# A change to a kernel

A Trainium2 kernel in Tile for eight cores. Each change is traced through the code before it is run; then its result is given, and at the end why.

## The inputs

From the reference program:

~~~python
D_MODEL = 2048
BATCH = 1
SEQ = 512
DEPTH = 1
HEAD_DIM = 128
MIX_WIDTH = D_MODEL
A_HEADS = MIX_WIDTH // (2 * HEAD_DIM)
B_HEADS = MIX_WIDTH // (2 * HEAD_DIM)
A_WIDTH = A_HEADS * HEAD_DIM
B_WIDTH = B_HEADS * HEAD_DIM
DIFF_DIM = HEAD_DIM // 2
IN_WIDTH = 3 * A_WIDTH + 3 * B_WIDTH
DILATED_CONFIGS = ((128, 1), (512, 4), (2048, 16))
ROPE_THETA = 500000.0
ROPE_FRACTION = 4
D_FF = ((-(-8 * D_MODEL // 3) + 255) // 256) * 256
Q_BLOCK = 128
RMS_EPS = 1e-6
SUBLN_EPS = 1e-5
NEG_INF = -1e30
kernel_name = 'hybrid_dilated_diff_attn_encoder_block'
_drawn_inputs = setup_float32
def setup_float32(seed: int = 0) -> dict:
    key = jax.random.key(0)
    ks = jax.random.split(key, 11)
    f32 = jnp.float32
    def dense(k, shape):
        return jax.random.normal(k, shape, f32) * (shape[-2] ** -0.5)
    def gain(k, shape):
        return 1.0 + 0.02 * jax.random.normal(k, shape, f32)
    return {
        'x': jax.random.normal(ks[0], (BATCH, SEQ, D_MODEL), f32),
        'norm_attn': gain(ks[1], (DEPTH, D_MODEL)),
        'w_in': dense(ks[2], (DEPTH, D_MODEL, IN_WIDTH)),
        'lambda_qk': 0.1 * jax.random.normal(ks[3], (DEPTH, 4, DIFF_DIM), f32),
        'subln': gain(ks[4], (DEPTH, 2 * DIFF_DIM)),
        'w_out': dense(ks[5], (DEPTH, MIX_WIDTH, D_MODEL)),
        'norm_ffn': gain(ks[6], (DEPTH, D_MODEL)),
        'w_gate': dense(ks[7], (DEPTH, D_MODEL, D_FF)),
        'w_up': dense(ks[8], (DEPTH, D_MODEL, D_FF)),
        'w_down': dense(ks[9], (DEPTH, D_FF, D_MODEL)),
        'norm_final': gain(ks[10], (D_MODEL,)),
    }
def setup_float32(seed=0):
    import zlib
    import numpy as np
    out = dict(_drawn_inputs(seed))
    spreads = {}
    factors = {'norm_attn': 2.67,
     'lambda_qk': 8.0,
     'subln': 5.097,
     'norm_ffn': 4.218,
     'norm_final': 2.864}
    for name, (base, spread) in spreads.items():
        noise = np.random.default_rng([zlib.crc32(name.encode()), seed]).standard_normal(out[name].shape)
        drawn = base * np.exp(spread * noise) if base else spread * noise
        out[name] = __import__('jax').numpy.asarray(drawn.astype(out[name].dtype))
    for name, factor in factors.items():
        out[name] = (out[name] * factor).astype(out[name].dtype)
    return out
def setup_inputs():
    return {k: jnp.asarray(v).astype(jnp.bfloat16) for k, v in setup_float32(0).items()}
~~~

## The kernel

This version passes the check below. Lines that stand in the diff are not repeated here, as marked.

~~~python
import numpy as np
import ml_dtypes
import concourse.bass as bass
from concourse import mybir
from concourse.kernels.custom_comms.mesh import tile_mesh_einops_device
from contextlib import ExitStack
BF = mybir.dt.bfloat16
F32 = mybir.dt.float32
F16 = mybir.dt.float16
U16 = mybir.dt.uint16
ALU = mybir.AluOpType
ACT = mybir.ActivationFunctionType
AX = mybir.AxisListType
ENG = mybir.EngineType
G8 = [list(range(8))]
CORES = ("core_a", "core_b", "hbm")
# ... lines 17 to 22 stand in the diff
        "w_out": (None, None, CORES),
        "norm_ffn": (None, CORES),
        "w_gate": (None, None, CORES),
        "w_up": (None, None, CORES),
        "w_down": (None, None, CORES),
        "norm_final": (CORES,),
    }
def _tables():
    def rope(width, comps):
        rot = width // 4
        inv = 500000.0 ** (-np.arange(0, rot, 2, dtype=np.float32) / rot)
        ang = np.arange(S, dtype=np.float32)[:, None] * inv[None, :].astype(np.float32)
        c, s = np.cos(ang).T, np.sin(ang).T
        r2 = rot // 2
        cos = np.ones((128, S), np.float32)
        sin = np.zeros((128, S), np.float32)
        perm = np.zeros((128, 128), np.float32)
        for k in range(comps):
            b = k * width
            cos[b : b + r2], cos[b + r2 : b + rot] = c, c
            sin[b : b + r2], sin[b + r2 : b + rot] = s, -s
            for i in range(r2):
                perm[b + r2 + i, b + i] = 1.0
                perm[b + i, b + r2 + i] = 1.0
        f = float(width) ** -0.25
# ... lines 48 to 62 stand in the diff
    out = outs[0]
    rope_np, perm_np, logc_np = _tables()
    ident_d = nc.inline_tensor(np.eye(128).astype(ml_dtypes.bfloat16), name="ident_tab")
    rope_d = nc.inline_tensor(rope_np, name="rope_tab")
    perm_d = nc.inline_tensor(perm_np, name="perm_tab")
    logc_d = nc.inline_tensor(logc_np, name="logc_tab")
    pid = nc.sync.partition_id()
    x = ins["x"][0]
    w_in = ins["w_in"][0]
    def after(ins_, dep):
        tc.add_manual_dep(
            ins_.ins,
            dep.ins.name,
            mybir.DependencyInfo(mybir.DependencyClass.Sync, mybir.DependencyReason.DATA),
            reason="pace",
        )
# ... lines 79 to 157 stand in the diff
        ones = pool.tile([128, 128], F32, name="ones")
        nc.vector.memset(ones[:], 1.0)
        ones16 = pool.tile([128, 128], F16, name="ones16")
        nc.vector.memset(ones16[:], 1.0)
        onesb = pool.tile([128, 1], BF, name="onesb")
        nc.vector.memset(onesb[:], 1.0)
        nc.scalar.preload_act_table_set("natural_log_exp_and_others")
        def rsqrt(ss, n, eps, name):
            t = pool.tile(list(ss.shape), F32, name=name + "_m", tag=name + "_m", bufs=2)
            nc.scalar.activation(t[:], ss, ACT.Ln, scale=1.0 / n, bias=eps)
# ... lines 168 to 175 stand in the diff
        hT = qp.tile([128, NK, S], F16, name="hT")
        def make_h(k):
# ... lines 178 to 184 stand in the diff
                nc.scalar.activation(hT[:, k, :], src, ACT.Copy, scale=gaf[:, k : k + 1])
        accq = pst([128, S], F32, "accqB", "acc")
        acck = pst([128, S], F32, "acckB", "acc")
        accv = pst([128, NT, 128], F32, "accvB", "acc")
        def mm_v(acc, w, k):
            for t in range(NT):
                nc.tensor.matmul(
                    acc[:, t, :],
                    hT[:, k, t * 128 : (t + 1) * 128],
                    w[:, k, 2, :],
                    start=k == 0 and t == 0,
# ... lines 196 to 242 stand in the diff
                cost, f = filler.pop(0)
# ... lines 244 to 272 stand in the diff
                if k == 0:
                    accA[2] = pst([128, NT, 128], F32, "accA2", "acc")
# ... lines 275 to 281 stand in the diff
                if head == 1 and j == 0 and r == 0:
                    wo[h] = pst([128, 2, 256], F32, f"wo{h}", "acc")
                return nc.tensor.matmul(
                    wo[h][:, j, :],
                    wo_sb[:, head * 8 + r, j * 128 : (j + 1) * 128],
                    yall[head][h][:, r, :],
                    start=head == 1 and j == 0 and r == 0,
                    stop=head == 0 and j == 1 and r == 7,
                    skip_group_check=True,
                )
            return f
        for i in range(2):
            for k in range(NK):
                filler.append((0.263, mk_qk(i, k)))
        for k in range(NK):
            filler.append((0.263, mk_v(k)))
# ... lines 298 to 453 stand in the diff
                nc.vector.scalar_tensor_tensor(
# ... lines 455 to 466 stand in the diff
                        sp[:, tt : tt + 1],
                        sqT[h][:, j, tt * 128 : (tt + 1) * 128],
                        onesb[:],
                        start=tt == 0 and j == 0,
# ... lines 471 to 481 stand in the diff
            for tt in range(2):
# ... lines 483 to 510 stand in the diff
                mine = fp.tile([128, 512 if c < 2 else 384], BF, name="mine", tag=f"mine{c}", bufs=2)
                for i in range(2):
                    if c == 2 and i == 1:
                        gm = gu(h, 2, 128, "acc", "gm")
# ... lines 515 to 524 stand in the diff
                    nc.scalar.activation(sg[0:n], g1[0:n], ACT.Silu)
                    u1 = fp.tile([128, 256], BF, name="u1", tag="u1", bufs=2)
                    nc.vector.tensor_tensor(u1[0:n], u, rbu, ALU.mult)
                    if n == 128:
                        nc.vector.tensor_tensor(mine[:, i * 256 : i * 256 + 256], sg[:], u1[:], ALU.mult)
                    else:
                        for o in range(2):
                            nc.vector.tensor_tensor(
                                mine[o * 64 : o * 64 + 64, 256:384],
                                sg[0:64, o * 128 : o * 128 + 128],
                                u1[0:64, o * 128 : o * 128 + 128],
# ... lines 536 to 562 stand in the diff
                for xx in (x1hi, x1lo):
                    for j in range(2):
                        nc.tensor.matmul(
                            po[tt][:, j * 128 : (j + 1) * 128],
                            xx[:, j, t * 128 : (t + 1) * 128],
                            ident[:],
                            start=False,
                            stop=False,
                            skip_group_check=True,
                        )
                for i in range(5):
# ... lines 574 to 580 stand in the diff
                            stop=i == 4 and r == 7,
                            skip_group_check=True,
                        )
                finish(t, po[tt])
~~~

## The check

Each version is built for the chip and then run in the instruction-level simulator with its race detector on. The run must end, and the outputs must be finite and agree with the reference within bounds. A version can fail by a data race, a semaphore race, a deadlock, NaN or inf, wrong values, a read of memory that it has not written, or a refusal by the build. The simulator fills memory that was never written with NaN and refuses most reads of bytes that still belong to an earlier tile. Tile gives a tile its slot at its first write; tiles of one tag take their slots in the order in which the code first writes them, while other ready work may be reordered; a deadlock over slots is found when the kernel is built.

## Change 1, to the kernel above

~~~diff
--- before.py
+++ after.py
@@ -17,6 +17,7 @@
 S, D, HD, FF = 512, 2048, 128, 704
 NT = S // 128
 NK = D // 128
+TOE = 2 * S - 128
 XS = 16.0
 def input_shard_spec():
     return {
@@ -48,15 +49,13 @@
         return cos * f, sin * f, perm
     ca, sa, pa = rope(128, 1)
     cb, sb, pb = rope(64, 2)
-    i = np.arange(S)
-    dist = np.abs(i[:, None] - i[None, :])
+    dist = np.abs(np.arange(128)[:, None] - np.arange(TOE)[None, :] + (TOE - S))
     cnt = (dist <= 64).astype(np.float64)
     cnt += (dist % 4 == 0) & (dist <= 256)
     cnt += dist % 16 == 0
     logc = np.where(cnt > 0, np.log(np.maximum(cnt, 1)), -1e30).astype(np.float32)
     rope_t = np.stack([ca, sa, cb, sb], 1).astype(np.float16)
     perm = np.stack([pa, pb, np.eye(128)], 1).astype(np.float16)
-    logc = logc.reshape(NT, 128, S).transpose(1, 0, 2).copy()
     return rope_t, perm, logc
 def kernel(tc, ins, outs):
     nc = tc.nc
@@ -79,79 +78,94 @@
     with ExitStack() as es:
         pool = es.enter_context(tc.sbuf_pool(name="pers", bufs=1))
         ps = es.enter_context(tc.psum_pool(name="ps", bufs=1))
-        BUFS = {"acc": 4, "s": 2, "m": 2}
+        BUFS = {"acc": 4, "s": 2}
+        SPLIT = {"pt": 2, "oy": 4}
+        banks = {k: ps.tile([128, 512], F32, name=k) for k in SPLIT}
+        turn = dict.fromkeys(SPLIT, 0)
         def pst(shape, dt, name, tag):
-            return ps.tile(shape, dt, name=name, tag=tag, bufs=BUFS[tag])
+            n = int(np.prod(shape[1:]))
+            if tag in SPLIT:
+                full = banks[tag][:] if dt == F32 else banks[tag][:].bitcast(dt)
+                w = 2048 // mybir.dt.size(dt) // SPLIT[tag]
+                at = turn[tag] * w
+                turn[tag] = (turn[tag] + 1) % SPLIT[tag]
+            else:
+                full = ps.tile([128, 2048 // mybir.dt.size(dt)], dt, name=name, tag=tag, bufs=BUFS[tag])
+                at = 0
+            t = full[0 : shape[0], at : at + n]
+            return t.rearrange("p (a b) -> p a b", a=shape[1]) if len(shape) == 3 else t
         qkv_es = ExitStack()
         qp = qkv_es.enter_context(tc.sbuf_pool(name="qkv", bufs=1))
-        es.enter_context(tc.manual_schedule(engines={ENG.PE, ENG.SP}))
+        es.enter_context(tc.manual_schedule(engines={ENG.PE, ENG.SP, ENG.Activation, ENG.DVE}))
         ident = pool.tile([128, 128], BF, name="ident")
-        nc.sync.dma_start(out=ident[:], in_=ident_d[:, :])
         xc = [qp.tile([128, NT, 256], BF, name="xc", tag="xc", bufs=4) for _ in range(8)]
         xsrc = x.rearrange("(t p) (c d) -> c p t d", p=128, c=8)
         wB = qp.tile([128, NK, 3, 128], BF, name="wB")
         wA = qp.tile([128, NK, 3, 128], BF, name="wA")
-        wv = w_in.rearrange("(c k p) (i h e) -> c p k i h e", c=8, k=2, p=128, i=6, h=8)
-        def load_w(c, k, dst, i0, i1, e0):
+        wv = w_in.rearrange("(k p) (i h e) -> k p i h e", p=128, i=6, h=8)
+        def load_w(k, dst, i0):
             nc.sync.dma_start(
-                out=dst[:, 2 * c + k, e0 : e0 + i1 - i0, :],
-                in_=wv[c, :, k, i0:i1, bass.ds(pid, 1), :].rearrange("p i h e -> p (i h) e"),
+                out=dst[:, k, :, :],
+                in_=wv[k, :, i0 : i0 + 3, bass.ds(pid, 1), :].rearrange("p i h e -> p (i h) e"),
             )
         nc.sync.dma_start(out=xc[0][:], in_=xsrc[0])
+        nc.scalar.dma_start(out=ident[:], in_=ident_d[:, :])
         gn = pool.tile([18, 128], BF, name="gn")
         nc.scalar.dma_start(out=gn[0:16, :], in_=ins["norm_attn"][0].rearrange("(k p) -> k p", p=128))
         nc.scalar.dma_start(out=gn[16:18, :], in_=ins["norm_ffn"][0].rearrange("(k p) -> k p", p=128))
         xs = pool.tile([128, NT, 256], BF, name="xs")
+        rope_t = qp.tile([128, 4, S], F16, name="rope_t")
+        perm = pool.tile([128, 3, 128], F16, name="perm")
+        lamt = pool.tile([128, 4, 64], BF, name="lamt")
+        subg = pool.tile([128, 128], BF, name="subg")
+        gfin = pool.tile([128, 256], BF, name="gfin")
+        logc = qp.tile([128, TOE], F32, name="logc")
+        wo_sb = qp.tile([128, 16, 256], BF, name="wo_sb")
         for c in range(8):
-            for k in range(2):
-                load_w(c, k, wB, 3, 6, 0)
+            load_w(2 * c, wB, 3)
+            load_w(2 * c + 1, wB, 3)
             if c < 7:
                 nc.sync.dma_start(out=xc[c + 1][:], in_=xsrc[c + 1])
             if c == 0:
                 nc.sync.dma_start(
-                    out=xs[:], in_=x.rearrange("(t p) (c d) -> p t c d", p=128, c=8)[:, :, bass.ds(pid, 1), :].rearrange("p t c d -> p (t c) d")
+                    out=xs[:],
+                    in_=x.rearrange("(t p) (c d) -> p t c d", p=128, c=8)[:, :, bass.ds(pid, 1), :].rearrange(
+                        "p t c d -> p (t c) d"
+                    ),
                 )
-        rope_t = qp.tile([128, 4, S], F16, name="rope_t")
-        nc.sync.dma_start(out=rope_t[:], in_=rope_d[:, :, :])
-        perm = pool.tile([128, 3, 128], F16, name="perm")
-        nc.sync.dma_start(out=perm[:], in_=perm_d[:, :, :])
-        lamt = pool.tile([128, 4, 64], BF, name="lamt")
-        nc.sync.dma_start(out=lamt[:], in_=ins["lambda_qk"][0].partition_broadcast(128))
-        subg = pool.tile([128, 128], BF, name="subg")
-        nc.sync.dma_start(out=subg[:], in_=ins["subln"][0].partition_broadcast(128))
-        for i0, i1 in ((0, 2), (2, 3)):
-            for c in range(8):
-                for k in range(2):
-                    load_w(c, k, wA, i0, i1, i0)
-        gfin = pool.tile([128, 256], BF, name="gfin")
+            if c == 5:
+                nc.sync.dma_start(out=rope_t[:], in_=rope_d[:, :, :])
+                nc.sync.dma_start(out=perm[:], in_=perm_d[:, :, :])
+                nc.sync.dma_start(out=lamt[:], in_=ins["lambda_qk"][0].partition_broadcast(128))
+                nc.sync.dma_start(out=subg[:], in_=ins["subln"][0].partition_broadcast(128))
+        for k in range(NK):
+            load_w(k, wA, 0)
+        nc.sync.dma_start(out=logc[:], in_=logc_d[:, :])
         nc.sync.dma_start(out=gfin[:], in_=ins["norm_final"][:].partition_broadcast(128))
-        logc = qp.tile([128, NT, S], F32, name="logc")
-        for h in range(2):
-            nc.sync.dma_start(out=logc[:, 2 * h : 2 * h + 2, :], in_=logc_d[:, 2 * h : 2 * h + 2, :])
-        wo_sb = pool.tile([128, 16, 256], BF, name="wo_sb")
-        for h in (1, 0):
-            nc.sync.dma_start(
-                out=wo_sb[:, 8 * h : 8 * h + 8, :],
-                in_=ins["w_out"][0][1024 * h : 1024 * (h + 1), :].rearrange("(k p) c -> p k c", p=128),
-            )
+        paced = []
+        def load(dst, src):
+            d = nc.sync.dma_start(out=dst, in_=src)
+            if len(paced) >= 3:
+                after(d, paced[-3])
+            paced.append(d)
+        wos = ins["w_out"][0].rearrange("(k p) c -> p k c", p=128)
+        for k in (8, 12, 0, 4):
+            load(wo_sb[:, k : k + 4, :], wos[:, k : k + 4, :])
         wgu_src = {n: ins[n][0].rearrange("(k p) c -> p k c", p=128) for n in ("w_gate", "w_up")}
         wgu = [pool.tile([128, NK, 512], BF, name=f"wgu{c}") for c in range(2)]
         wgu.append(pool.tile([128, NK, 384], BF, name="wgu2"))
         def load_gu(c):
-            r = []
             if c < 2:
-                for n, at in (("w_gate", 0), ("w_up", 256)):
-                    for k in (0, 8):
-                        r.append(nc.sync.dma_start(
-                            out=wgu[c][:, k : k + 8, at : at + 256], in_=wgu_src[n][:, k : k + 8, 256 * c : 256 * c + 256]
-                        ))
+                parts = (("w_gate", 256 * c, 256 * c + 256, 0), ("w_up", 256 * c, 256 * c + 256, 256))
             else:
-                for n, c0, c1, at in (("w_gate", 512, 704, 0), ("w_up", 640, 704, 192), ("w_up", 512, 640, 256)):
-                    for k in (0, 8):
-                        r.append(nc.sync.dma_start(
-                            out=wgu[2][:, k : k + 8, at : at + c1 - c0], in_=wgu_src[n][:, k : k + 8, c0:c1]
-                        ))
-            return r
+                parts = (("w_gate", 512, 704, 0), ("w_up", 640, 704, 192), ("w_up", 512, 640, 256))
+            for n, c0, c1, at in parts:
+                for k in range(0, NK, 4):
+                    load(wgu[c][:, k : k + 4, at : at + c1 - c0], wgu_src[n][:, k : k + 4, c0:c1])
+        load_gu(0)
+        load_gu(1)
+        warm = pool.tile([128, 128], BF, name="warm")
+        nc.vector.memset(warm[:], 0.0)
         epst = pool.tile([128, 2], F32, name="epst")
         nc.vector.memset(epst[:, 0:1], 1e-6)
         nc.vector.memset(epst[:, 1:2], 1e-6 / XS**2)
@@ -168,8 +182,8 @@
             r = pool.tile(list(ss.shape), F32, name=name, tag=name, bufs=2)
             nc.scalar.activation(r[:], t[:], ACT.Exp, scale=-0.5)
             return r
-        gps = pst([128, 18], BF, "gps", "m")
-        nc.tensor.transpose(gps[:], gn[:], ident[0:18, 0:18])
+        gps = pst([128, 18], BF, "gps", "oy")
+        nc.tensor.transpose(gps, gn[:], ident[0:18, 0:18])
         gaf = pool.tile([128, 18], F32, name="gaf")
         nc.vector.tensor_scalar(gaf[:, 0:16], gps[:, 0:16], 1.0 / XS, None, ALU.mult)
         nc.vector.tensor_copy(gaf[:, 16:18], gps[:, 16:18])
@@ -178,7 +192,7 @@
             pt = pst([128, NT, 128], BF, f"xT{k}", "s")
             for t in range(NT):
                 nc.tensor.transpose(pt[:, t, :], xc[k // 2][:, t, (k % 2) * 128 : (k % 2) * 128 + 128], ident[:])
-            src = pt[:].rearrange("p t c -> p (t c)")
+            src = pt.rearrange("p t c -> p (t c)")
             if k % 2 == 0:
                 nc.vector.tensor_scalar(hT[:, k, :], src, gaf[:, k : k + 1], None, ALU.mult)
             else:
@@ -196,47 +210,53 @@
                     stop=k == NK - 1 and t == NT - 1,
                     skip_group_check=True,
                 )
+        ssx = pool.tile([128, NT], F32, name="ssx")
+        sqj = pool.tile([128, 256], BF, name="sqj", bufs=2)
+        ssall = pool.tile([128, 8, NT], F32, name="ssall")
+        ss1 = pool.tile([128, NT], F32, name="ss1")
+        rbc1 = qp.tile([128, S], F16, name="rbc1")
+        dg1 = qp.tile([128, NT, 128], F16, name="dg1")
+        tabs = qp.tile([128, 4, S], F16, name="tabs")
+        lsum = pool.tile([128, 2], F32, name="lsum")
+        ljunk = pool.tile([128, 64], F32, name="ljunk")
+        lexp = pool.tile([128, 2], F32, name="lexp")
+        nlam = pool.tile([128, 1], F32, name="nlam")
+        subgf = pool.tile([128, 128], F32, name="subgf")
+        def mk_tab(i):
+            nc.vector.tensor_tensor(tabs[:, i, :], rope_t[:, i, :], rbc1[:], ALU.mult)
         make_h(0)
         make_h(1)
-        ssx = pool.tile([128, NT], F32, name="ssx")
-        sqj = pool.tile([128, 256], BF, name="sqj", bufs=2)
-        last = None
         for k in range(NK):
-            nc.tensor.matmul(accq[:], wB[:, k, 0, :], hT[:, k, :], start=k == 0, stop=k == NK - 1)
-            nc.tensor.matmul(acck[:], wB[:, k, 1, :], hT[:, k, :], start=k == 0, stop=k == NK - 1)
+            nc.tensor.matmul(accq, wB[:, k, 0, :], hT[:, k, :], start=k == 0, stop=k == NK - 1)
+            nc.tensor.matmul(acck, wB[:, k, 1, :], hT[:, k, :], start=k == 0, stop=k == NK - 1)
             mm_v(accv, wB, k)
             if k + 2 < NK:
                 make_h(k + 2)
-            if k in (2, 3, 4, 5):
-                t = k - 2
-                nc.scalar.activation(sqj[:], xs[:, t, :], ACT.Square, accum_out=ssx[:, t : t + 1])
-        ssall = pool.tile([128, 8, NT], F32, name="ssall")
-        tile_mesh_einops_device(tc, ssall[:], ssx[:], repeat="R p t -> S p R t", replica_groups=G8)
-        ss1 = pool.tile([128, NT], F32, name="ss1")
-        nc.vector.tensor_reduce(ss1[:], ssall[:].rearrange("p r t -> p t r"), AX.X, ALU.add)
-        rs1 = rsqrt(ss1[:], D * XS**2, epst[:, 1:2], "rs1")
-        rbc1 = qp.tile([128, S], F16, name="rbc1")
-        dg1 = qp.tile([128, NT, 128], F16, name="dg1")
-        for t in range(NT):
-            nc.vector.tensor_scalar(dg1[:, t, :], perm[:, 2, :], rs1[:, t : t + 1], None, ALU.mult)
-        rb_ps = pst([128, S], F32, "rb_ps", "m")
-        nc.tensor.matmul(rb_ps[:], ones16[:], dg1[:].rearrange("p t j -> p (t j)"), start=True, stop=True)
-        nc.scalar.copy(rbc1[:], rb_ps[:])
-        tabs = qp.tile([128, 4, S], F16, name="tabs")
-        for i in (2, 3, 0, 1):
-            nc.vector.tensor_tensor(tabs[:, i, :], rope_t[:, i, :], rbc1[:], ALU.mult)
-        lsum = pool.tile([128, 2], F32, name="lsum")
-        ljunk = pool.tile([128, 64], F32, name="ljunk")
-        for i in range(2):
-            nc.vector.tensor_tensor_reduce(
-                ljunk[:], lamt[:, 2 * i, :], lamt[:, 2 * i + 1, :], 1.0, 0.0, ALU.mult, ALU.add, lsum[:, i : i + 1]
-            )
-        lexp = pool.tile([128, 2], F32, name="lexp")
-        nc.scalar.activation(lexp[:], lsum[:], ACT.Exp)
-        nlam = pool.tile([128, 1], F32, name="nlam")
-        nc.vector.scalar_tensor_tensor(nlam[:], lexp[:, 1:2], -0.2, lexp[:, 0:1], ALU.add, ALU.subtract)
-        subgf = pool.tile([128, 128], F32, name="subgf")
-        nc.vector.tensor_scalar(subgf[:], subg[:], 0.8, None, ALU.mult)
+            if k in (2, 3):
+                for t in (2 * k - 4, 2 * k - 3):
+                    nc.scalar.activation(sqj[:], xs[:, t, :], ACT.Square, accum_out=ssx[:, t : t + 1])
+            if k == 3:
+                tile_mesh_einops_device(tc, ssall[:], ssx[:], repeat="R p t -> S p R t", replica_groups=G8)
+            if k == 10:
+                nc.vector.tensor_reduce(ss1[:], ssall[:].rearrange("p r t -> p t r"), AX.X, ALU.add)
+                rs1 = rsqrt(ss1[:], D * XS**2, epst[:, 1:2], "rs1")
+                for t in range(NT):
+                    nc.vector.tensor_scalar(dg1[:, t, :], perm[:, 2, :], rs1[:, t : t + 1], None, ALU.mult)
+            if k == 12:
+                rb_ps = pst([128, S], F32, "rb_ps", "s")
+                nc.tensor.matmul(rb_ps, ones16[:], dg1[:].rearrange("p t j -> p (t j)"), start=True, stop=True)
+                nc.scalar.copy(rbc1[:], rb_ps)
+            if k == 13:
+                mk_tab(2)
+                mk_tab(3)
+            if k == 15:
+                for i in range(2):
+                    nc.vector.tensor_tensor_reduce(
+                        ljunk[:], lamt[:, 2 * i, :], lamt[:, 2 * i + 1, :], 1.0, 0.0, ALU.mult, ALU.add, lsum[:, i : i + 1]
+                    )
+                nc.scalar.activation(lexp[:], lsum[:], ACT.Exp)
+                nc.vector.scalar_tensor_tensor(nlam[:], lexp[:, 1:2], -0.2, lexp[:, 0:1], ALU.add, ALU.subtract)
+                nc.vector.tensor_scalar(subgf[:], subg[:], 0.8, None, ALU.mult)
         filler = []
         def fill(us):
             while filler and us > 0:
@@ -244,29 +264,31 @@
                 f()
                 us -= cost
         v = {h: qp.tile([128, NT, 128], BF, name=f"v{h}") for h in (0, 1)}
-        def evac_v(acc, h):
-            for t in range(NT):
+        def evac_v(acc, h, ts):
+            for t in ts:
                 nc.scalar.activation(v[h][:, t, :], acc[:, t, :], ACT.Copy, scale=rs1[:, t : t + 1])
-        def rope_a(a, head, name):
+        def rope_raw(a, name):
             raw = qp.tile([128, S], F16, name=name + "_raw", tag="raw", bufs=2)
-            nc.scalar.copy(raw[:], a[:])
+            nc.scalar.copy(raw[:], a)
+            return raw
+        def rope_u(raw, head, name):
             u = qp.tile([128, 2, S], F16, name=name + "_u", tag="u", bufs=2)
             for i in range(2):
                 nc.vector.tensor_tensor(u[:, i, :], raw[:], tabs[:, 2 * head + i, :], ALU.mult)
             return u
-        def rope_b(u, head, name):
-            p = pst([128, S], F32, name + "_rot", "s")
-            nc.tensor.matmul(p[:], perm[:, 2, :], u[:, 0, :], start=True, stop=False)
-            nc.tensor.matmul(p[:], perm[:, head, :], u[:, 1, :], start=False, stop=True)
+        def rope_o(u, head, name, tag):
+            p = pst([128, S], F32, name + "_rot", tag)
+            nc.tensor.matmul(p, perm[:, 2, :], u[:, 0, :], start=True, stop=False)
+            nc.tensor.matmul(p, perm[:, head, :], u[:, 1, :], start=False, stop=True)
             o = qp.tile([128, S], F16, name=name)
-            nc.scalar.copy(o[:], p[:])
+            nc.scalar.copy(o[:], p)
             return o
         accA = {}
         def mk_qk(i, k):
             def f():
                 if k == 0:
                     accA[i] = pst([128, S], F32, f"accA{i}", "acc")
-                nc.tensor.matmul(accA[i][:], wA[:, k, i, :], hT[:, k, :], start=k == 0, stop=k == NK - 1)
+                nc.tensor.matmul(accA[i], wA[:, k, i, :], hT[:, k, :], start=k == 0, stop=k == NK - 1)
             return f
         def mk_v(k):
             def f():
@@ -275,7 +297,7 @@
                 mm_v(accA[2], wA, k)
             return f
         yT = {h: [qp.tile([128, 256], BF, name=f"yT{h}{i}") for i in range(2)] for h in (0, 1)}
-        yall = {h: [pool.tile([128, 8, 256], BF, name=f"yall{h}{i}") for i in range(2)] for h in (0, 1)}
+        yall = {h: [qp.tile([128, 8, 256], BF, name=f"yall{h}{i}") for i in range(2)] for h in (0, 1)}
         wo = {}
         def mk_wo(head, h, j, r):
             def f():
@@ -298,156 +320,178 @@
         def small(name, n=1):
             return qp.tile([128, n], F32, name=name, tag="sm" + name, bufs=2)
         def do_T(p):
-            pt = pst([128, NT, 128], BF, "pT", "m")
+            pt = pst([128, NT, 128], BF, "pT", "pt")
             for kb in range(NT):
                 nc.tensor.transpose(pt[:, kb, :], p[:, kb * 128 : (kb + 1) * 128], ident[:])
             return pt
         def do_PV(pts, h):
-            o = pst([128, 128], F32, "o", "m")
+            o = pst([128, 128], F32, "o", "oy")
             for kb in range(NT):
-                nc.tensor.matmul(o[:], pts[:, kb, :], v[h][:, kb, :], start=kb == 0, stop=kb == NT - 1)
+                nc.tensor.matmul(o, pts[:, kb, :], v[h][:, kb, :], start=kb == 0, stop=kb == NT - 1)
             return o
-        def do_Y(y, h, t):
-            yp = pst([128, 128], BF, "ytp", "m")
-            nc.tensor.transpose(yp[:], y[:], ident[:])
-            nc.scalar.copy(yT[h][t // 2][:, (t % 2) * 128 : (t % 2) * 128 + 128], yp[:])
-            if t % 2 == 1:
-                tile_mesh_einops_device(
-                    tc, yall[h][t // 2][:], yT[h][t // 2][:], repeat="R p s -> S p R s", replica_groups=G8
-                )
-        def att_B(t):
-            p, dd = [], []
-            for c in range(2):
-                s = pst([128, S], F32, "sB", "s")
-                nc.tensor.matmul(
-                    s[:], qB[c * 64 : (c + 1) * 64, t * 128 : (t + 1) * 128], kB[c * 64 : (c + 1) * 64, :], start=True, stop=True
-                )
-                nm = small(f"nm{c}")
-                nc.vector.tensor_reduce(nm[:], s[:], AX.X, ALU.max, negate=True)
+        class Att:
+            def __init__(self, h, t):
+                self.h, self.t = h, t
+            def y_out(self):
+                h, t = self.h, self.t
+                yp = pst([128, 128], BF, "ytp", "oy")
+                nc.tensor.transpose(yp, self.y[:], ident[:])
+                nc.scalar.copy(yT[h][t // 2][:, (t % 2) * 128 : (t % 2) * 128 + 128], yp)
+                if t % 2 == 1:
+                    tile_mesh_einops_device(
+                        tc, yall[h][t // 2][:], yT[h][t // 2][:], repeat="R p s -> S p R s", replica_groups=G8
+                    )
+        class AttB(Att):
+            def scores(self):
+                t = self.t
+                self.s = []
+                for c in range(2):
+                    s = pst([128, S], F32, "sB", "s")
+                    cs = slice(c * 64, c * 64 + 64)
+                    nc.tensor.matmul(s, qB[cs, t * 128 : (t + 1) * 128], kB[cs, :], start=True, stop=True)
+                    self.s.append(s)
+            def maxes(self):
+                self.nm = []
+                for c in range(2):
+                    nm = small(f"nm{c}")
+                    nc.vector.tensor_reduce(nm[:], self.s[c], AX.X, ALU.max, negate=True)
+                    self.nm.append(nm)
+                self.p, self.d = [], []
+            def exp(self, c):
                 pc = qp.tile([128, S], BF, name=f"pB{c}", tag=f"pB{c}", bufs=2)
                 dc = small(f"d{c}")
-                nc.scalar.activation(pc[:], s[:], ACT.Exp, bias=nm[:], accum_out=dc[:])
-                p.append(pc)
-                dd.append(dc)
-            yield
-            r1 = small("r1")
-            nc.vector.reciprocal(r1[:], dd[1][:])
-            cc = small("cc")
-            nc.vector.tensor_scalar(cc[:], dd[0][:], r1[:], nlam[:], ALU.mult, ALU.mult)
-            a = qp.tile([128, S], BF, name="aB", tag="aB", bufs=2)
-            nc.vector.scalar_tensor_tensor(a[:], p[1][:], cc[:], p[0][:], ALU.mult, ALU.add)
-            e = small("eB")
-            nc.vector.tensor_scalar(e[:], dd[0][:], dd[0][:], 1e-5, ALU.mult, ALU.mult)
-            pt = do_T(a)
-            pts = qp.tile([128, NT, 128], BF, name="pts", tag="pts", bufs=2)
-            nc.scalar.copy(pts[:], pt[:])
-            yield
-            o = do_PV(pts, 1)
-            ss = small("ssB")
-            jk = qp.tile([128, 128], BF, name="jk", tag="jk", bufs=2)
-            nc.scalar.activation(jk[:], o[:], ACT.Square, accum_out=ss[:])
-            m = rsqrt(ss[:], HD, e[:], "mB")
-            y = qp.tile([128, 128], BF, name="yB", tag="yB", bufs=2)
-            nc.vector.scalar_tensor_tensor(y[:], o[:], m[:], subgf[:], ALU.mult, ALU.mult)
-            yield
-            do_Y(y, 1, t)
-        def att_A(t):
-            s = pst([128, S], F32, "sA", "s")
-            nc.tensor.matmul(s[:], qA[:, t * 128 : (t + 1) * 128], kA[:], start=True, stop=True)
-            sm = qp.tile([128, S], F32, name="smA", tag="smA", bufs=2)
-            mx = small("mxA")
-            nc.vector.tensor_tensor_reduce(sm[:], s[:], logc[:, t, :], 1.0, -3e38, ALU.add, ALU.max, mx[:])
-            nm = small("nmA")
-            nc.vector.tensor_scalar(nm[:], mx[:], -1.0, None, ALU.mult)
-            p = qp.tile([128, S], BF, name="pA", tag="pA", bufs=2)
-            d = small("dA")
-            nc.scalar.activation(p[:], sm[:], ACT.Exp, bias=nm[:], accum_out=d[:])
-            yield
-            r = small("rA")
-            nc.vector.reciprocal(r[:], d[:])
-            pt = do_T(p)
-            pts = qp.tile([128, NT, 128], BF, name="pts", tag="pts", bufs=2)
-            nc.vector.tensor_copy(pts[:], pt[:])
-            yield
-            o = do_PV(pts, 0)
-            y = qp.tile([128, 128], BF, name="yA", tag="yA", bufs=2)
-            nc.vector.tensor_scalar(y[:], o[:], r[:], None, ALU.mult)
-            yield
-            do_Y(y, 0, t)
-        def step(g):
-            next(g, None)
-        uq = rope_a(accq, 1, "qB")
-        uk = rope_a(acck, 1, "kB")
-        evac_v(accv, 1)
-        fill(2.0)
-        qB = rope_b(uq, 1, "qB")
-        kB = rope_b(uk, 1, "kB")
+                nc.scalar.activation(pc[:], self.s[c], ACT.Exp, bias=self.nm[c][:], accum_out=dc[:])
+                self.p.append(pc)
+                self.d.append(dc)
+            def comb(self):
+                d = self.d
+                r1 = small("r1")
+                nc.vector.reciprocal(r1[:], d[1][:])
+                cc = small("cc")
+                nc.vector.tensor_scalar(cc[:], d[0][:], r1[:], nlam[:], ALU.mult, ALU.mult)
+                self.a = qp.tile([128, S], BF, name="aB", tag="aB", bufs=2)
+                nc.vector.scalar_tensor_tensor(self.a[:], self.p[1][:], cc[:], self.p[0][:], ALU.mult, ALU.add)
+                self.e = small("eB")
+                nc.vector.tensor_scalar(self.e[:], d[0][:], d[0][:], 1e-5, ALU.mult, ALU.mult)
+            def trans(self):
+                pt = do_T(self.a)
+                self.pts = qp.tile([128, NT, 128], BF, name="pts", tag="pts", bufs=3)
+                nc.scalar.copy(self.pts[:], pt)
+            def pv(self):
+                self.o = do_PV(self.pts, 1)
+                self.ss = small("ssB")
+                jk = qp.tile([128, 128], BF, name="jk", tag="jk", bufs=2)
+                nc.scalar.activation(jk[:], self.o, ACT.Square, accum_out=self.ss[:])
+                self.m = rsqrt(self.ss[:], HD, self.e[:], "mB")
+            def norm(self):
+                self.y = qp.tile([128, 128], BF, name="yB", tag="yB", bufs=2)
+                nc.vector.scalar_tensor_tensor(self.y[:], self.o, self.m[:], subgf[:], ALU.mult, ALU.mult)
+        class AttA(Att):
+            def scores(self):
+                t = self.t
+                s = pst([128, S], F32, "sA", "s")
+                nc.tensor.matmul(s, qA[:, t * 128 : (t + 1) * 128], kA[:], start=True, stop=True)
+                sm = qp.tile([128, S], F32, name="smA", tag="smA", bufs=2)
+                mx = small("mxA")
+                at = S - 128 - 128 * t
+                nc.vector.tensor_tensor_reduce(sm[:], s, logc[:, at : at + S], 1.0, -3e38, ALU.add, ALU.max, mx[:])
+                nm = small("nmA")
+                nc.vector.tensor_scalar(nm[:], mx[:], -1.0, None, ALU.mult)
+                self.p = qp.tile([128, S], BF, name="pA", tag="pA", bufs=2)
+                self.d = small("dA")
+                nc.scalar.activation(self.p[:], sm[:], ACT.Exp, bias=nm[:], accum_out=self.d[:])
+            def trans(self):
+                pt = do_T(self.p)
+                self.pts = qp.tile([128, NT, 128], BF, name="pts", tag="pts", bufs=3)
+                nc.vector.tensor_copy(self.pts[:], pt)
+                self.r = small("rA")
+                nc.vector.reciprocal(self.r[:], self.d[:])
+            def pv(self):
+                self.o = do_PV(self.pts, 0)
+                self.y = qp.tile([128, 128], BF, name="yA", tag="yA", bufs=2)
+                nc.vector.tensor_scalar(self.y[:], self.o, self.r[:], None, ALU.mult)
+        B = [AttB(1, t) for t in range(NT)]
+        A = [AttA(0, t) for t in range(NT)]
+        def slot_B(n, f):
+            if 0 <= n - 3:
+                B[n - 3].y_out()
+            if n < NT:
+                B[n].scores()
+                B[n].maxes()
+                B[n].exp(0)
+            fill(f[0])
+            if 0 <= n - 2 < NT:
+                B[n - 2].pv()
+            if 0 <= n - 1 < NT:
+                B[n - 1].comb()
+            if n < NT:
+                B[n].exp(1)
+            if 0 <= n - 2 < NT:
+                B[n - 2].norm()
+            fill(f[1])
+            if 0 <= n - 1 < NT:
+                B[n - 1].trans()
+            fill(f[2])
+        raw_q = rope_raw(accq, "qB")
+        raw_k = rope_raw(acck, "kB")
+        u_q = rope_u(raw_q, 1, "qB")
+        u_k = rope_u(raw_k, 1, "kB")
+        fill(1.8)
+        qB = rope_o(u_q, 1, "qB", "s")
+        fill(0.5)
+        kB = rope_o(u_k, 1, "kB", "s")
+        evac_v(accv, 1, range(NT))
+        mk_tab(0)
+        mk_tab(1)
         fill(1.0)
-        gB = [att_B(t) for t in range(NT)]
-        step(gB[0])
-        fill(1.5)
-        ropeA = False
-        for t in range(NT):
-            step(gB[t])
-            if t + 1 < NT:
-                step(gB[t + 1])
-            fill(0.9)
-            step(gB[t])
-            fill(0.9)
-            if not ropeA and len(filler) <= NK:
-                ropeA = True
-                uqA = rope_a(accA[0], 0, "qA")
-                ukA = rope_a(accA[1], 0, "kA")
-            step(gB[t])
-            fill(0.6)
+        slot_B(0, (0.7, 0.7, 0.7))
+        slot_B(1, (0.5, 0.7, 0.6))
+        raw_q = rope_raw(accA[0], "qA")
+        u_q = rope_u(raw_q, 0, "qA")
+        slot_B(2, (0.5, 0.7, 0.6))
+        qA = rope_o(u_q, 0, "qA", "acc")
+        slot_B(3, (0.5, 0.7, 0.6))
+        fill(max(0, len(filler) - NK) * 0.26)
+        raw_k = rope_raw(accA[1], "kA")
+        u_k = rope_u(raw_k, 0, "kA")
+        fill(1.2)
+        kA = rope_o(u_k, 0, "kA", "acc")
+        slot_B(4, (0.5, 0.5, 0.5))
+        A[0].scores()
+        slot_B(5, (0.5, 0.3, 0.3))
+        A[1].scores()
         fill(100)
-        evac_v(accA[2], 0)
-        if not ropeA:
-            uqA = rope_a(accA[0], 0, "qA")
-            ukA = rope_a(accA[1], 0, "kA")
-        qA = rope_b(uqA, 0, "qA")
-        kA = rope_b(ukA, 0, "kA")
+        evac_v(accA[2], 0, range(NT))
         for h in range(2):
             for j in range(2):
                 for r in range(8):
                     filler.append((0.132, mk_wo(1, h, j, r)))
-        gA = [att_A(t) for t in range(NT)]
-        fill(0.4)
-        step(gA[0])
-        step(gA[1])
-        fill(0.4)
+        A[0].trans()
+        slot_B(6, (0, 0, 0))
+        fill(0.5)
         for t in range(NT):
-            step(gA[t])
+            A[t].pv()
             if t + 2 < NT:
-                step(gA[t + 2])
+                A[t + 2].scores()
+            fill(0.5)
+            if t + 1 < NT:
+                A[t + 1].trans()
             fill(0.4)
-            step(gA[t])
-            fill(0.4)
-            step(gA[t])
-        xTp = [pst([128, NT, 128], BF, "xTp", "s") for _ in range(2)]
+            A[t].y_out()
         xT = pool.tile([128, 2, S], BF, name="xT")
         xg2 = pool.tile([128, 2, S], F32, name="xg2")
         for j in range(2):
+            xTp = pst([128, NT, 128], BF, "xTp", "pt")
             for t in range(NT):
-                nc.tensor.transpose(xTp[j][:, t, :], xs[:, t, j * 128 : (j + 1) * 128], ident[:])
-            nc.scalar.copy(xT[:, j, :], xTp[j][:].rearrange("p t c -> p (t c)"))
+                nc.tensor.transpose(xTp[:, t, :], xs[:, t, j * 128 : (j + 1) * 128], ident[:])
+            nc.scalar.copy(xT[:, j, :], xTp.rearrange("p t c -> p (t c)"))
             nc.vector.tensor_scalar(xg2[:, j, :], xT[:, j, :], gaf[:, 16 + j : 17 + j], None, ALU.mult)
         fill(100)
-        for c in range(3):
-            load_gu(c)
-        qkv_es.close()
-        fp = es.enter_context(tc.sbuf_pool(name="ffn", bufs=1, reuse_waits="tile"))
-        h2 = [fp.tile([128, 8, 2, 256], BF, name=f"h2_{i}") for i in range(2)]
-        x1T = fp.tile([128, 2, S], F32, name="x1T")
-        x1hi = fp.tile([128, 2, S], BF, name="x1hi")
-        x1lo = fp.tile([128, 2, S], BF, name="x1lo")
-        rbc2 = fp.tile([128, S], F32, name="rbc2")
-        identf = fp.tile([128, 128], F32, name="identf")
-        nc.vector.tensor_copy(identf[:], ident[:])
+        h2 = [pool.tile([128, 8, 2, 256], BF, name=f"h2_{i}") for i in range(2)]
         sqT = []
         for h in range(2):
             hs = slice(h * 256, h * 256 + 256)
-            hg = fp.tile([128, 2, 256], BF, name="hg", tag="hg", bufs=2)
+            hg = pool.tile([128, 2, 256], BF, name="hg", tag="hg", bufs=2)
             for j in range(2):
                 for r in range(8):
                     mk_wo(0, h, j, r)()
@@ -455,12 +499,22 @@
                     hg[:, j, :], wo[h][:, j, :], gaf[:, 16 + j : 17 + j], xg2[:, j, hs], ALU.mult, ALU.add
                 )
             tile_mesh_einops_device(tc, h2[h][:], hg[:], repeat="R p j s -> S p R j s", replica_groups=G8)
-            nc.vector.tensor_tensor(x1T[:, :, hs], wo[h][:], xT[:, :, hs], ALU.add)
+        qkv_es.close()
+        fp = es.enter_context(tc.sbuf_pool(name="ffn", bufs=1, reuse_waits="tile"))
+        x1T = fp.tile([128, 2, S], F32, name="x1T")
+        x1hi = fp.tile([128, 2, S], BF, name="x1hi")
+        x1lo = fp.tile([128, 2, S], BF, name="x1lo")
+        rbc2 = fp.tile([128, S], F32, name="rbc2")
+        identf = fp.tile([128, 128], F32, name="identf")
+        nc.vector.tensor_copy(identf[:], ident[:])
+        for h in range(2):
+            hs = slice(h * 256, h * 256 + 256)
+            nc.vector.tensor_tensor(x1T[:, :, hs], wo[h], xT[:, :, hs], ALU.add)
             sq = fp.tile([128, 2, 256], BF, name="sq2", tag="sq2", bufs=2)
             nc.scalar.activation(sq[:], x1T[:, :, hs], ACT.Square)
             sqT.append(sq)
-        def norm2(h):
-            sp = pst([128, 2], F32, "ss2p", "m")
+        def norm2_send(h):
+            sp = pst([128, 2], F32, "ss2p", "oy")
             for tt in range(2):
                 for j in range(2):
                     nc.tensor.matmul(
@@ -471,11 +525,13 @@
                         stop=tt == 1 and j == 1,
                         skip_group_check=True,
                     )
-            ssp = pool.tile([128, 2], F32, name="ssp", tag="ssp", bufs=2)
-            nc.scalar.copy(ssp[:], sp[:])
-            ssa = pool.tile([128, 8, 2], F32, name="ssa", tag="ssa", bufs=2)
+            ssp = fp.tile([128, 2], F32, name="ssp", tag="ssp", bufs=2)
+            nc.scalar.copy(ssp[:], sp)
+            ssa = fp.tile([128, 8, 2], F32, name="ssa", tag="ssa", bufs=2)
             tile_mesh_einops_device(tc, ssa[:], ssp[:], repeat="R p t -> S p R t", replica_groups=G8)
-            ss2 = pool.tile([128, 2], F32, name="ss2", tag="ss2", bufs=2)
+            return ssa
+        def norm2_recv(ssa):
+            ss2 = fp.tile([128, 2], F32, name="ss2", tag="ss2", bufs=2)
             nc.vector.tensor_reduce(ss2[:], ssa[:].rearrange("p r t -> p t r"), AX.X, ALU.add)
             rs2 = rsqrt(ss2[:], D, epst[:, 0:1], "rs2")
             dg = fp.tile([128, 2, 128], F32, name="dg2", tag="dg2", bufs=2)
@@ -483,28 +539,27 @@
                 nc.vector.tensor_scalar(dg[:, tt, :], identf[:], rs2[:, tt : tt + 1], None, ALU.mult)
             return dg
         def bcast2(h, dg):
-            p = pst([128, 256], F32, "rb2", "m")
-            nc.tensor.matmul(p[:], ones[:], dg[:].rearrange("p t j -> p (t j)"), start=True, stop=True)
-            nc.scalar.copy(rbc2[:, h * 256 : h * 256 + 256], p[:])
-        dg2 = [norm2(0), norm2(1)]
-        for j in range(2):
-            nc.scalar.copy(x1hi[:, j, :], x1T[:, j, :])
-            nc.vector.tensor_tensor(x1lo[:, j, :], x1T[:, j, :], x1hi[:, j, :], ALU.subtract)
+            p = pst([128, 256], F32, "rb2", "pt")
+            nc.tensor.matmul(p, ones[:], dg[:].rearrange("p t j -> p (t j)"), start=True, stop=True)
+            nc.scalar.copy(rbc2[:, h * 256 : h * 256 + 256], p)
+        def gu(h, c, off, tag, name):
+            a = pst([128, 256], F32, name, tag)
+            for n in range(NK):
+                nc.tensor.matmul(
+                    a, wgu[c][:, n, off : off + 128], h2[h][:, n // 2, n % 2, :], start=n == 0, stop=n == NK - 1
+                )
+            return a
+        ssa = [norm2_send(0), norm2_send(1)]
+        load_gu(2)
         wd = fp.tile([128, 8, 5, 256], BF, name="wd")
         wd6 = fp.tile([128, 8, 256], BF, name="wd6")
         wds = ins["w_down"][0].rearrange("(r f) c -> f r c", r=8)
         for i in range(5):
-            nc.sync.dma_start(out=wd[:, :, i, :], in_=wds[i * 128 : (i + 1) * 128, :, :])
+            for r in (0, 4):
+                load(wd[:, r : r + 4, i, :], wds[i * 128 : (i + 1) * 128, r : r + 4, :])
         for o in range(2):
-            nc.sync.dma_start(out=wd6[o * 64 : o * 64 + 64, :, :], in_=wds[640:704, :, :])
+            load(wd6[o * 64 : o * 64 + 64, :, :], wds[640:704, :, :])
         actg = [[fp.tile([128, 8, w], BF, name=f"actg{h}{c}") for c, w in enumerate((512, 512, 384))] for h in range(2)]
-        def gu(h, c, off, tag, name):
-            a = pst([128, 256], F32, name, tag)
-            for n in range(NK):
-                nc.tensor.matmul(
-                    a[:], wgu[c][:, n, off : off + 128], h2[h][:, n // 2, n % 2, :], start=n == 0, stop=n == NK - 1
-                )
-            return a
         for h in range(2):
             rb = rbc2[:, h * 256 : h * 256 + 256]
             for c in range(3):
@@ -515,10 +570,12 @@
                         g, u, n, rbu = gm[0:64, :], gm[64:128, :], 64, rb[64:128, :]
                     else:
                         n, rbu = 128, rb
-                        g = gu(h, c, i * 128, "acc", "g")[:]
-                        u = gu(h, c, 256 + i * 128, "s", "u")[:]
-                    if c == 0 and i == 0:
-                        bcast2(h, dg2[h])
+                        g = gu(h, c, i * 128, "acc", "g")
+                        u = gu(h, c, 256 + i * 128, "s", "u")
+                    if h == 0 and c == 0 and i == 0:
+                        dg2 = [norm2_recv(ssa[0]), norm2_recv(ssa[1])]
+                        bcast2(0, dg2[0])
+                        bcast2(1, dg2[1])
                     g1 = fp.tile([128, 256], F32, name="g1", tag="g1", bufs=2)
                     nc.vector.tensor_tensor(g1[0:n], g, rb[0:n, :], ALU.mult)
                     sg = fp.tile([128, 256], BF, name="sg", tag="sg", bufs=2)
@@ -536,27 +593,34 @@
                                 ALU.mult,
                             )
                 tile_mesh_einops_device(tc, actg[h][c][:], mine[:], repeat="R p f -> S p R f", replica_groups=G8)
+                if h == 0 and c == 0:
+                    for j in range(2):
+                        nc.scalar.copy(x1hi[:, j, :], x1T[:, j, :])
+                        nc.vector.tensor_tensor(x1lo[:, j, :], x1T[:, j, :], x1hi[:, j, :], ALU.subtract)
         tc.keep_in_program_order(nc.scalar.preload_act_table_set("natural_log_exp_and_others"))
         def finish(t, po):
             pay = fp.tile([128, 258], U16, name="pay", tag="pay", bufs=2)
             sq = fp.tile([128, 256], BF, name="sq3", tag="sq3", bufs=2)
-            nc.scalar.activation(sq[:], po[:], ACT.Square, accum_out=pay[:, 256:258].bitcast(F32))
-            nc.vector.tensor_tensor(pay[:, 0:256].bitcast(BF), po[:], gfin[:], ALU.mult)
+            nc.scalar.activation(sq[:], po, ACT.Square, accum_out=pay[:, 256:258].bitcast(F32))
+            nc.vector.tensor_tensor(pay[:, 0:256].bitcast(BF), po, gfin[:], ALU.mult)
             fin = fp.tile([128, 8, 258], U16, name="fin", tag="fin", bufs=2)
             tile_mesh_einops_device(tc, fin[:], pay[:], repeat="R p f -> S p R f", replica_groups=G8)
             ss3 = fp.tile([128, 1], F32, name="ss3", tag="ss3", bufs=2)
             nc.vector.tensor_reduce(ss3[:], fin[:, :, 256:258].bitcast(F32).rearrange("p r o -> p (r o)"), AX.X, ALU.add)
             r3 = rsqrt(ss3[:], D, epst[:, 0:1], "r3")
-            o = fp.tile([128, 8, 256], BF, name="o", tag="o", bufs=1)
-            nc.vector.tensor_scalar(o[:], fin[:, :, 0:256].bitcast(BF), r3[:], None, ALU.mult)
-            nc.sync.dma_start(out=out[0, t * 128 : (t + 1) * 128, :], in_=o[:].rearrange("p r f -> p (r f)"))
+            o = fp.tile([128, 8, 256], BF, name="o", tag="o", bufs=2)
+            for r in range(0, 8, 4):
+                nc.vector.tensor_scalar(o[:, r : r + 4], fin[:, r : r + 4, 0:256].bitcast(BF), r3[:], None, ALU.mult)
+                nc.sync.dma_start(
+                    out=out[0, t * 128 : (t + 1) * 128, 256 * r : 256 * r + 1024], in_=o[:, r : r + 4].rearrange("p r f -> p (r f)")
+                )
         for h in range(2):
             po = [pst([128, 256], F32, "po", "acc") for _ in range(2)]
             for r in range(8):
                 for tt in range(2):
                     ks = slice(64 * tt, 64 * tt + 64)
                     nc.tensor.matmul(
-                        po[tt][:], actg[h][2][ks, r, 256:384], wd6[ks, r, :], start=r == 0, stop=False, skip_group_check=True
+                        po[tt], actg[h][2][ks, r, 256:384], wd6[ks, r, :], start=r == 0, stop=False, skip_group_check=True
                     )
             for tt in range(2):
                 t = 2 * h + tt
@@ -574,7 +638,7 @@
                     for r in range(8):
                         at = (i % 2) * 256 + tt * 128
                         nc.tensor.matmul(
-                            po[tt][:],
+                            po[tt],
                             actg[h][i // 2][:, r, at : at + 128],
                             wd[:, r, i, :],
                             start=False,
~~~

### Trace

1. The hunks, in order.
- Tables: `TOE = 896`. `logc` goes from `[128, 4, 512]` to a `[128, 896]` band table.
- `pst`: tag "m" is replaced by two fixed banks, `pt` (2 parts) and `oy` (4 parts). It now returns access patterns.
- `manual_schedule` adds Activation and DVE.
- Loads: `load_w` takes one k; `ident` goes to the scalar queue; `load` chains each DMA to the third one before it. `wo_sb` and `yall` move to `qp`; `h2` and `hg` move to `pool`.
- Projection loop: the norm work is placed at k = 2, 3, 10, 12, 13 and 15.
- Attention: generators become `AttB`/`AttA` with `slot_B`; `pts` gets 3 buffers; `qA`/`kA` rotations use "acc".
- FFN: `qkv_es.close()` comes later, `norm2` is split in two, `x1hi`/`x1lo` move, `o` is double-buffered and stored in halves.

2. Band table. It holds `|p - j + 384|`, since `TOE - S` is 384. The read takes `at = 384 - 128*t`, so column j = at + m gives p + 128t - m, the true distance. At t=0 the slice is 384:896 and ends exactly at TOE; at t=3 it is 0:512. Values and bounds agree.

3. Banks. "acc" 4 + "s" 2 + `pt` 1 + `oy` 1 = 8, all of PSUM. Widths: `pt` in BF is 1024/2 = 512 columns, what `[128, 4, 128]` needs; in F32 it is 256, what `rb2` needs. `oy` in F32 is 128, what `o` needs; in BF it is 256 against 128 used. Both dtypes give the same byte offset per turn, so mixed use does not shift the parts.

4. Rotating parts are not fresh tiles, so nothing protects a part whose reader is written after its next writer. `oy`: `gps` turn 0, read at once by `gaf`. Slot 2: B0 `pv` turn 1, read by Square and by `norm` in the same slot. Slot 3: B0 `ytp` turn 2, B1 `o` turn 3. Slot 4: turns 0 and 1; slot 5: turns 2 and 3; slot 6: turn 0. In the A loop `o` and `ytp` are read in the call that wrote them. `pt`: each `do_T` is followed at once by its copy; eight of those plus two `xTp` leave turn 0, so `bcast2(0)` and `bcast2(1)` take different halves. No reader comes after a reuse.

5. Do written-bits leak between parts? The Trainium skill's PSUM page says `first_mm` clears bits for the whole bank in the written quadrants, and that a 2-byte transpose does so too. An open sum in `oy` would be spoiled by a neighbour. `do_PV` issues its four matmuls back to back, and so does `norm2_send`; PE is in program order, so no other `oy` write falls between. `sp` column 1 starts with its bit cleared by the tt=0, j=0 matmul and overwrites. The long-open `wo[h]` sums sit in whole "acc" banks. No sum is cut.

6. Collision: PE may write one quarter of `oy` while ACT reads another. The PSUM page makes same bank and quadrant an error for two engines, even at disjoint columns. Here all parts are views of one tensor, `banks[tag]`, and Tile serializes same-bank pairs of two engines within a tensor. That holds for ACT Square against DVE `norm` as well.

7. "acc" slots by filler count, each unit 0.263, 48 units. `fill(1.8)` pops 7, 0.5 pops 2, 1.0 pops 4: 13. Slot 0 pops 9: 22. Slot 1 pops 2+3+3 = 8: 30. Slot 2: 38. Slot 3: 46. `fill(1.2)` takes the last 2. accA0 first writes at pop 1 (fourth slot); accA1 at pop 17, after `raw_q` read `accq`; accA2 at pop 33, in slot 2, after `raw_k` read `acck`. `rope_raw(accA[0])` is written at pop 30, after accA0 finished at 16. The `qA` rotation at 38 finds accv read by `evac_v`; `rope_raw(accA[1])` comes at 46, after pop 32. The `kA` rotation reuses accA0's slot or another already read. `wo[0]` and `wo[1]` come after `evac_v(accA[2])`. No "acc" tile waits on a later reader.

8. "s" slots. `make_h` uses one at a time with an immediate reader. `rb_ps` at k=12 comes between `make_h(14)` and `make_h(15)` and is copied at once. Slot n takes two; s0 is read by `exp(0)` and s1 by `exp(1)` before slot n+1. `sA` is consumed at once by its reduce. With PE, SP, ACT and DVE all in code order, every slot wait points backwards.

9. SBUF rotation. `pB0` of B[2] reuses B[0]'s buffer, read by `comb` in slot 1. `eB` of B[0] is written in slot 1 and read in slot 2. `yB` is read one slot later, with two buffers. `pA`: A[2].scores follows A[0].trans; A[3].scores follows A[1].trans, written at t=0. `rA`: `A[t].pv` precedes `A[t+1].trans`. `raw` and `u` have two buffers, and their third use follows the second rope's reads. Closed.

10. SP order. `xc[4]` waits for `make_h(0)` and `make_h(1)`, needing only `xc[0]`, `ident` and `gaf`. `xc[7]`, issued at c=6, waits for `make_h(6)`/`make_h(7)`, issued at k=4 and 5; those need wB up to 5, already queued. `perm` is queued at c=5, used at k=10. `load` makes a DMA wait on an earlier SP DMA; the edge names the later instruction first and the earlier by name. No printed line of the passing code calls `after`, a small unknown; the order of arguments suits a later instruction waiting for an earlier one.

11. Names before first use. `rs1` is set at k=10, before `evac_v`. `tabs` 2 and 3 at k=13 serve head 1; 0 and 1 come before the A ropes. `rbc1` comes at k=12. `ssx` columns 0 to 3 are filled at k=2 and 3, before the mesh at k=3. `nlam` and `subgf` at k=15 precede slot 1. `warm` is written and never read, which harms nothing printed.

12. Pool close. The head-0 `mk_wo` matmuls, the last readers of `wo_sb` and `yall`, come before `qkv_es.close()`. `xT`, `xg2`, `xs` and `h2` are in `pool`. `ssa` now lies in reused memory as a mesh target; `actg` was already such a target, though the helper's handshake is not printed.

13. Space, per partition: `pool` about 78 KB (weights 45,056, `h2` 16,384, `xg2` 4,096 and smaller); `qkv` about 118.8 KB (`wA`+`wB` 24,576, `hT` 16,384, `yall` 16,384 and the rest). Near 197 KB against about 208 KiB. `ffn`, about 112 KB, is smaller than `qkv`.

14. Tail. `wd` halves r=0 and 4 cover 8 rows; `wgu2` covers 192+64+128 = 384. Output halves land at columns 0 and 1024. `norm2_recv` and both `bcast2` calls come before the first read of `rb`; `x1hi`/`x1lo` are written in h=0, c=0, before the down projection. Legal operands: each DVE read with PSUM has one PSUM tensor input.

15. No fault was met. The riskiest new access is the shared `oy`/`pt` banks, closed by the immediate readers and the back-to-back matmuls in `do_PV`. What remains open is the untested `after` call and the mesh helper. The forecast is a pass.

Verdict before the run: it passes the check (chance of passing: 80 in 100).

### Result

The version passed the check.

## Why change 1 passed

A near version deadlocked:

~~~text
concourse.bass_interp.DeadlockException: Deadlock detected!
Core 0, ins I-963, BassTilePoolBoundary (release boundary of pool qkv) from kernel.py::490 deadlocked waiting for instruction I-1002, InstMatmult from kernel.py::306 to complete in instruction I-963
Core 0, ins I-963, BassTilePoolBoundary (release boundary of pool qkv) from kernel.py::490 deadlocked waiting for instruction I-1004, InstMatmult from kernel.py::306 to complete in instruction I-963
Core 0, ins I-963, BassTilePoolBoundary (release boundary of pool qkv) from concourse/kernels
~~~

From that version to this one:

~~~diff
--- before.py
+++ after.py
@@ -488,17 +488,9 @@
             nc.vector.tensor_scalar(xg2[:, j, :], xT[:, j, :], gaf[:, 16 + j : 17 + j], None, ALU.mult)
         fill(100)
-        qkv_es.close()
-        fp = es.enter_context(tc.sbuf_pool(name="ffn", bufs=1, reuse_waits="tile"))
-        h2 = [fp.tile([128, 8, 2, 256], BF, name=f"h2_{i}") for i in range(2)]
-        x1T = fp.tile([128, 2, S], F32, name="x1T")
-        x1hi = fp.tile([128, 2, S], BF, name="x1hi")
-        x1lo = fp.tile([128, 2, S], BF, name="x1lo")
-        rbc2 = fp.tile([128, S], F32, name="rbc2")
-        identf = fp.tile([128, 128], F32, name="identf")
-        nc.vector.tensor_copy(identf[:], ident[:])
+        h2 = [pool.tile([128, 8, 2, 256], BF, name=f"h2_{i}") for i in range(2)]
         sqT = []
         for h in range(2):
             hs = slice(h * 256, h * 256 + 256)
-            hg = fp.tile([128, 2, 256], BF, name="hg", tag="hg", bufs=2)
+            hg = pool.tile([128, 2, 256], BF, name="hg", tag="hg", bufs=2)
             for j in range(2):
                 for r in range(8):
@@ -508,4 +500,12 @@
                 )
             tile_mesh_einops_device(tc, h2[h][:], hg[:], repeat="R p j s -> S p R j s", replica_groups=G8)
+        qkv_es.close()
+        fp = es.enter_context(tc.sbuf_pool(name="ffn", bufs=1, reuse_waits="tile"))
+        x1T = fp.tile([128, 2, S], F32, name="x1T")
+        x1hi = fp.tile([128, 2, S], BF, name="x1hi")
+        x1lo = fp.tile([128, 2, S], BF, name="x1lo")
+        rbc2 = fp.tile([128, S], F32, name="rbc2")
+        identf = fp.tile([128, 128], F32, name="identf")
+        nc.vector.tensor_copy(identf[:], ident[:])
         for h in range(2):
             hs = slice(h * 256, h * 256 + 256)
~~~

The likeliest place to break was the `qkv` release. Change 1 moves `wo_sb` and `yall` into `qp`, and both are read by the head-0 `mk_wo(0, h, j, r)()` matmuls. Those matmuls must therefore not stand behind anything that waits for the `qkv` release.

The near version closed the pool right after `fill(100)` and only then ran the `mk_wo` loop. Its message names that: the `release boundary of pool qkv`, I-963, waits for I-1002 and I-1004, `InstMatmult`, which carry higher ids. Both come from kernel.py::306, which by the hunk headers is the `return nc.tensor.matmul(` in `mk_wo`, and kernel.py::490 is the early `qkv_es.close()`. What the matmuls wait for in turn is not printed. Likely the later instructions stand behind the boundary, as the engines now follow code order and `hg` and `h2` came from the new `ffn` pool.

In the passing version the `mk_wo` loop, the `hg` writes and both `h2` meshes precede `qkv_es.close()`, with `h2` and `hg` taken from `pool`. After the close only `fp` tiles and persistent ones such as `xT` are used. Before change 1 the early close was safe because `wo_sb` and `yall` stood in `pool`.

The rule, that a pool's release waits for every accessor of its tiles so no accessor may stand behind an instruction that waits for that release, comes from the message and the code.

On a chip. No chip run of this version is shown, and a pass in the simulator leaves that open.

The trace in hindsight. Step 12 decided it: "come before `qkv_es.close()`" is the line order that the near version lacked.

Step 7's counts hold on a recount (13, 22, 30, 38, 46 and 48 pops); it leaves out the later "acc" tiles, those of the FFN and `po`.

Step 10's `after` is defined in the printed code but had no earlier call, and step 12's mesh handshake lies in a helper that is not printed; the pass settles both for the simulator. Step 13 names only some of the tiles in its sums; the rest can be added up from the printed code.

To carry over. When tiles move into a pool that is closed midway, check that every instruction reading them is written before the close, above all under a manual schedule that keeps engines in code order.
